# A change to a kernel

A Trainium2 kernel in Tile. Each change is traced through the code before it is run; then its result is given, and at the end why.

## The inputs

From the reference program:

~~~python
D_MODEL = 1024
BATCH = 1
SEQ = 256
DEPTH = 2
GRID_W = 64
CTX_LEN = 256
HEAD_DIM = 64
Q_BLOCK = 128
ROPE_THETA = 10000.0
EPS = 1e-6
N_EVEN = (DEPTH + 1) // 2
N_ODD = DEPTH // 2
A_WIDTH = D_MODEL // 2
A_GROUPS = A_WIDTH // HEAD_DIM
CHUNK = 128
B_HEADS = D_MODEL // (4 * HEAD_DIM)
B_WIDTH = B_HEADS * 2 * HEAD_DIM
E_SPLITS = (A_WIDTH, 2 * A_WIDTH, 2 * A_WIDTH + B_WIDTH, 2 * A_WIDTH + 2 * B_WIDTH)
E_IN = 2 * A_WIDTH + 3 * B_WIDTH
C_HEADS = (D_MODEL // 2) // HEAD_DIM
C_KV_HEADS = 2
C_GROUP = C_HEADS // C_KV_HEADS
C_WIDTH = C_HEADS * HEAD_DIM
C_KV_WIDTH = C_KV_HEADS * HEAD_DIM
D_WIDTH = D_MODEL // 2
D_BLOCKS = D_WIDTH // HEAD_DIM
CONV_W = 4
LRU_C = 8.0
O_SPLITS = (C_WIDTH, C_WIDTH + C_KV_WIDTH, C_WIDTH + 2 * C_KV_WIDTH, C_WIDTH + 2 * C_KV_WIDTH + D_WIDTH)
O_IN = C_WIDTH + 2 * C_KV_WIDTH + 2 * D_WIDTH
FFN_DIM = 2816
N_EXPERTS = 8
TOP_K = 2
kernel_name = 'hybrid_diffusion_gmlp_diffattn_gqa_rglru_moe'
~~~

The reference program's inputs, by name, type and shape:

~~~text
x: float32 [1, 256, 1024]
c: float32 [1, 1024]
ctx: float32 [1, 256, 1024]
c_ctx: float32 [1024]
w_mod: float32 [2, 1024, 6144]
b_mod: float32 [2, 6144]
norm_mix_g: float32 [2, 1024]
norm_ffn_g: float32 [2, 1024]
w_out: float32 [2, 1024, 1024]
e_w_in: float32 [1, 1024, 2560]
a_norm_g: float32 [1, 512]
a_ws: float32 [1, 8, 128, 128]
a_bs: float32 [1, 8, 128]
b_qnorm_g: float32 [1, 64]
b_knorm_g: float32 [1, 64]
b_lq1: float32 [1, 64]
b_lk1: float32 [1, 64]
b_lq2: float32 [1, 64]
b_lk2: float32 [1, 64]
b_subln_g: float32 [1, 128]
ffn_w1: float32 [1, 1024, 2816]
ffn_w3: float32 [1, 1024, 2816]
ffn_w2: float32 [1, 2816, 1024]
o_w_in: float32 [1, 1024, 1792]
c_qnorm_g: float32 [1, 64]
c_knorm_g: float32 [1, 64]
d_conv_w: float32 [1, 4, 512]
d_conv_b: float32 [1, 512]
d_wa: float32 [1, 2, 8, 64, 64]
d_ba: float32 [1, 2, 512]
d_wx: float32 [1, 2, 8, 64, 64]
d_bx: float32 [1, 2, 512]
d_lambda: float32 [1, 2, 512]
router_w: float32 [1, 1024, 8]
router_b: float32 [1, 8]
moe_w1: float32 [1, 8, 1024, 2816]
moe_w3: float32 [1, 8, 1024, 2816]
moe_w2: float32 [1, 8, 2816, 1024]
~~~

## The kernel

This version passes the check below. Parts that the changes do not touch are left out, as marked.

~~~python
# ... lines 1 to 4 stand in the diff
import concourse.bass as bass
import concourse.tile as tile
from concourse import mybir
from concourse.bass_utils import run_bass_kernel_spmd
F32 = mybir.dt.float32
F32R = mybir.dt.float32r
I32 = mybir.dt.int32
AF = mybir.ActivationFunctionType
# ... lines 13 to 16 left out
D = 1024
T = 256
FF = 2816
NE = 8
EPS = 1e-6
GRID_W = 64
# ... lines 23 to 37 stand in the diff
    cos = np.zeros((T, 64), np.float32)
    sin = np.zeros((T, 64), np.float32)
    for a, pos in enumerate((t // GRID_W, t % GRID_W)):
        ang = pos.astype(np.float32)[:, None] * freqs[None, :]
        for b, sgn in enumerate((1.0, -1.0)):
            o = a * 32 + b * 16
            cos[:, o:o + 16] = np.cos(ang)
            sin[:, o:o + 16] = sgn * np.sin(ang)
# ... lines 46 to 52 left out
    c[:, C_LOW:C_LOW + 64] = np.tril(np.ones((8, 8)), -1).reshape(1, 64)
    c[:, C_E:C_E + 8] = np.arange(8)
    c[:, C_CAP:C_CAP + 8] = np.array(CAPS) + 0.5
# ... lines 56 to 58 left out
def layout(inputs):
    a = {n: np.ascontiguousarray(np.asarray(v)) for n, v in inputs.items()}
    wr = a["router_w"][0].reshape(8, 128, NE).transpose(1, 0, 2).reshape(128, 64)
    vec = np.concatenate([a[n].reshape(-1, 128).T for n, _ in SMALL] + [wr], axis=1)
    brow = np.zeros((32, 512), np.float32)
    for q, (l, s) in enumerate(DEFERRED):
        for half in range(2):
            brow[q * 4 + half * 2:q * 4 + half * 2 + 2] = a["b_mod"][l, s * 1024 + half * 512:s * 1024 + half * 512 + 512]
    gone = [n for n, _ in SMALL if n != "norm_ffn_g"] + ["router_w"]
    return {**{n: v for n, v in a.items() if n not in gone}, "vec": np.ascontiguousarray(vec), "brow": brow, "cst": shape_constants()}
FILL = dict(
    k0=((0, 6),), v0=((0, 8),), va0=((0, 7),), ua0=((0, 9), (0, 4), (0, 5)), out0=(),
    ffn=((), ((0, 10),), ((0, 11),), ((1, 0), (1, 4)), ((1, 2), (1, 5)), ((1, 1), (1, 6)), ((1, 3), (1, 7)), ((1, 8), (1, 9)), ((1, 10), (1, 11))),
)
VEC = ((0, 9),)
DEFERRED = ((0, 2), (0, 5), (1, 2), (1, 3), (1, 4), (1, 5))
class Net:
    def __init__(self, tc, I, out):
        self.tc, self.nc, self.I, self.out = tc, tc.nc, I, out
# ... lines 78 to 83 stand in the diff
    def spawn(self, gen, delay=0):
        task = [delay, gen]
        self.tasks.append(task)
        if delay <= 0:
            self.advance(task)
# ... lines 89 to 93 left out
    def pump(self, n=1):
        for _ in range(n):
            for task in list(self.tasks):
                task[0] -= 1
                if task[0] <= 0:
                    self.advance(task)
    def drain(self):
        while self.tasks:
            self.pump()
    def pool(self, name, bufs=1, **k):
        return self.tc.tile_pool(name=name, bufs=bufs, reuse_waits="tile", **k)
    def ps(self, name="ps"):
        return self.pp.tile([128, 512], F32, tag="ps", name=name)
    def row(self, name="row", dt=F32):
        return self.rp.tile([128, 512], dt, tag="row", name=name)
    def split(self, hi, lo, src):
# ... lines 110 to 129 stand in the diff
            if w["raw"] is None:
                a, b = w["shape"]
                w["raw"] = self.wtile("raw", F32)[:, 0:a * b].rearrange("p (a b) -> p a b", a=a)
                for p0, p1, src in w["parts"]:
                    self.load = self.nc.sync.dma_start(w["raw"][p0:p1], src() if callable(src) else src)
            if w["split"] and splits > 0:
                splits -= 1
                if w["hl"] is None:
                    a, b = w["shape"]
                    hi, lo = (self.wtile(k, F32R)[:, 0:a * b].rearrange("p (a b) -> p a b", a=a) for k in ("whi", "wlo"))
                    nc, raw = self.nc, w["raw"]
                    nc.scalar.activation(hi, raw, AF.Copy)
                    n = 0 if self.share is None else int(self.share * b) // 32 * 32
                    nc.vector.tensor_tensor(lo[:, :, n:], raw[:, :, n:], hi[:, :, n:], op=ALU.subtract)
                    if n:
                        nc.gpsimd.tensor_tensor(lo[:, :, :n], raw[:, :, :n], hi[:, :, :n], op=ALU.subtract)
                    w["hl"] = (hi, lo)
    def W(self, key):
        w = self.plan[self.pos]
        assert w["key"] == key, (w["key"], key)
        self.ahead(None, 1 if w["split"] else 0)
        self.pos += 1
        self.last = w["raw"]
        return w["hl"] if w["split"] else w["raw"]
    def mm3(self, o, lh, ll, rh, rl, start, stop):
        mm = self.nc.tensor.matmul
        mm(o, lh, rh, start=start, stop=False)
        mm(o, lh, rl, start=False, stop=False)
        mm(o, ll, rh, start=False, stop=stop)
    def powm(self, out, ss, n):
        g = self.nc.gpsimd
        g.tensor_scalar(out, ss, 1.0 / n, EPS, op0=ALU.mult, op1=ALU.add)
        g.tensor_tensor(out, out, self.mhalf[:, 0:out.shape[-1]] if len(out.shape) == 2 else self.mhalf, op=ALU.pow)
    def setup(self):
        nc, I, es = self.nc, self.I, self.es
# ... lines 165 to 170 stand in the diff
        cp = self.cp
        vec = cp.tile([128, I["vec"].shape[1]], F32, name="vec")
        nc.sync.dma_start(vec, I["vec"])
        self.ahead(2, 0)
        cst = cp.tile([128, C_N], F32, name="cst")
        nc.sync.dma_start(cst[:, 0:C_ID + 128], I["cst"][:, 0:C_ID + 128])
        self.cst = cst
        self.ident = cst[:, C_ID:C_ID + 128]
        X = self.xp.tile([128, 4, D], F32, name="X")
        self.X = X
        for b in range(4):
            nc.sync.dma_start(X[:, b], I["ctx" if b > 1 else "x"][0, (b % 2) * 128:(b % 2 + 1) * 128])
# ... lines 183 to 188 left out
        self.rows = ExitStack()
        self.rp = self.rows.enter_context(self.pool("rows", bufs=11, side="right"))
# ... lines 191 to 246 left out
    def setup0(self, p):
        nc, I, cp, cst = self.nc, self.I, self.cp, self.cst
# ... lines 249 to 264 left out
        for i, nm in enumerate(("b_lq1", "b_lk1", "b_lq2", "b_lk2")):
# ... lines 266 to 275 left out
    def plan_mod(self, *chunks):
        for l, ci in chunks:
            for h in range(2):
                src = self.I["w_mod"][l, h * 512:(h + 1) * 512, ci * 512:(ci + 1) * 512]
                self.plan_w(("mod", l, ci, h), src.rearrange("(k p) f -> p k f", p=128), (4, 512), False)
    def mod_chunk(self, l, ci, delay=1):
        nc, I = self.nc, self.I
        s, half = ci // 2, ci % 2
        ps = self.ps("pmod")
        for h in range(2):
            raw = self.W(("mod", l, ci, h))
            for k in range(4):
                nc.tensor.matmul(ps[k * 32:k * 32 + 32], self.cv[:, h * 4 + k], raw[:, k], start=h == 0, stop=h == 1,
                                 tile_position=(0, 32 * k))
# ... lines 290 to 316 left out
        nc.vector.tensor_tensor(out, out, b.unsqueeze(2).broadcast_to([128, 4, 2]), op=ALU.add)
        return
        yield
    def mod_vec(self, p, l, ci, delay):
        v = self.nc.vector
        s, half = ci // 2, ci % 2
        acc = [p.tile([128, 512], F32, tag="macc", name="macc", bufs=4) for _ in range(1 if l == 1 and s > 1 else 2)]
        for h in range(2):
            raw = self.W(("mod", l, ci, h))
# ... lines 326 to 363 left out
    def mod_wide(self, pool, l, s, js=(0,), out=None, col=None):
# ... lines 365 to 369 left out
        for j in js:
            G = pool.tile([128, D], F32, tag="ga", name="ga", bufs=len(js)) if out is None else out
            src = d.rearrange("(a j) f -> j a f", j=2)[j]
            nc.sync.dma_start(G.rearrange("p (a f) -> p a f", a=2), src.partition_broadcast(128))
            Gs.append(G)
        if col is not None:
            src = d.rearrange("(a j) (k p) -> j p a k", j=2, p=128)[0]
# ... lines 377 to 379 left out
    def rms(self, b, scratch):
        nc = self.nc
        ss = self.mp.tile([128, 2], F32, tag="ss", name="ss", bufs=8)
        rs = self.mp.tile([128, 1], F32, tag="rs", name="rs", bufs=8)
# ... lines 384 to 388 left out
    def rstd(self, b, out):
        rs = self.rms(b, out)
        for i, o in enumerate(out):
            self.nc.vector.tensor_scalar(o, self.X[:, b, i * 512:(i + 1) * 512], rs, None, op0=ALU.mult)
    def norm_T(self, l, which, b, xn, k4):
# ... lines 394 to 400 left out
        pt = self.ps("ptn")
        t = self.row("nt")
        for i in range(4):
            cs = slice(i * 128, (i + 1) * 128)
# ... lines 405 to 414 left out
    def norm_block(self, l, which, b, ready=None):
# ... lines 416 to 422 left out
    def until(self, cond):
        while not cond():
            self.pump()
    def plan_rows(self, key, wsrc, n):
        nk = 2048 // n
        for h in range(8 // nk):
            self.plan_w((key, h), wsrc[h * nk * 128:(h + 1) * nk * 128].rearrange("(k p) f -> p k f", p=128), (nk, n))
    def rows_half(self, key, h, ps, blocks, n, w=None):
        nk = 2048 // n
# ... lines 432 to 442 left out
        ps = [self.ps() for _ in blocks]
# ... lines 444 to 460 left out
    def head_norm_rope(self, ps, nh, tabs, b, perm=False):
        nc = self.nc
        W = nh * 64
        t1, qn = self.row("t1")[:, 0:W], self.row("qn")[:, 0:W]
        ss = self.mp.tile([128, 8], F32, tag="hss", name="hss", bufs=4)[:, 0:nh]
        rs = self.mp.tile([128, 8], F32, tag="hrs", name="hrs", bufs=4)[:, 0:nh]
        v3 = lambda a: a.rearrange("p (h d) -> p h d", d=64)
        nc.scalar.activation(t1, ps, AF.Square)
        nc.vector.tensor_reduce(ss, v3(t1), axis=AX.X, op=ALU.add)
# ... lines 470 to 493 left out
        nc.scalar.activation(out, ps, AF.Copy, scale=0.5)
# ... lines 495 to 498 left out
    def split_evac(self, hi, lo, ps):
        self.nc.scalar.activation(hi, ps, AF.Copy)
        self.nc.vector.tensor_tensor(lo, ps, hi, op=ALU.subtract)
# ... lines 502 to 508 left out
        order = [h * 4 + k for h in halves for k in range(4)]
# ... lines 510 to 515 left out
        def mm(kk, b, ps, w):
            bs = slice(b * 128, (b + 1) * 128)
            self.mm3(ps, yT[0][:, kk, bs], yT[1][:, kk, bs], w[0][:, kk % 4], w[1][:, kk % 4], kk == order[0], kk == order[-1])
        y_tile(order[0])
        y_tile(order[1])
        ps = [self.ps() for _ in blocks]
        for i, kk in enumerate(order):
# ... lines 523 to 554 left out
        nk = (4 - kb0) * 128
        Ps, ss = [], []
# ... lines 557 to 570 left out
        pt = self.ps("pt")
        for kb in range(nk // 128):
            nc.tensor.transpose(pt[:, kb * 128:(kb + 1) * 128], Ps[0][:, kb * 128:(kb + 1) * 128], self.ident)
        PT = self.row("PT")
# ... lines 575 to 588 left out
        nc.vector.tensor_tensor(v3(yb), v3(po), r4.unsqueeze(2).broadcast_to([128, 4, 128]), op=ALU.mult)
        nc.gpsimd.tensor_tensor(v3(yb), v3(yb), self.sub.unsqueeze(1).broadcast_to([128, 4, 128]), op=ALU.mult)
    def startup(self, mp):
        nc = self.nc
        X4 = range(4)
        with self.pool("start") as p:
# ... lines 595 to 597 left out
            def turn(b, xn):
                for k4 in range(2):
                    pt = self.ps("ptn")
                    for i in range(4):
                        nc.tensor.transpose(pt[:, i * 128:(i + 1) * 128], xn[k4][:, i * 128:(i + 1) * 128], self.ident)
                    dst = xT[:, k4 * 4:k4 * 4 + 4, b * 128:(b + 1) * 128]
                    src = pt.rearrange("p (k t) -> p k t", k=4)
                    if k4:
                        nc.vector.tensor_copy(dst, src)
                    else:
                        nc.scalar.activation(dst, src, AF.Copy)
# ... lines 609 to 633 left out
            self.drain()
# ... lines 635 to 638 left out
            self.drain()
# ... lines 640 to 645 left out
    def layer0_mixer(self):
# ... lines 647 to 651 left out
        ps = self.startup(p)
        with self.pool("mix0b") as p:
# ... lines 654 to 685 left out
                    po = self.ps("po")
# ... lines 687 to 695 left out
                ss = self.mp.tile([128, 1], F32, tag="ss", name="ss", bufs=8)
                rs = self.mp.tile([128, 1], F32, tag="rs", name="rs", bufs=8)
# ... lines 698 to 729 left out
            self.drain()
# ... lines 731 to 745 left out
    def plan_ffn(self):
        I = self.I
        last = FF // 256 - 1
# ... lines 749 to 766 left out
                gh = p.tile([128, 2, 512], F32R, tag="gh", name="gh", bufs=2)
                gl = p.tile([128, 2, 512], F32R, tag="gl", name="gl", bufs=2)
                ws = [self.W(("ffn_w1", c)), None]
                parts = (slice(0, 256), slice(256, 512)) if c == 0 else (slice(0, 512),)
                po = {(f, m): self.ps("ph") for f in range(2) for m in range(2)} if c == 0 else {}
# ... lines 772 to 780 left out
                                po[f, m] = self.ps("ph")
# ... lines 782 to 794 left out
            def down(cs, gs):
                ws = [self.W(("ffn_w2", c)) for c in cs]
                steps = [(g, w, f) for g, w in zip(gs, ws) for f in range(2)]
                for b2 in range(2):
                    py = {(b, n): self.ps("py") for b in (0, 1) for n in (0, 1)}
                    for i, ((gh, gl), w, f) in enumerate(steps):
                        for b in range(2):
                            bs = slice((b2 * 2 + b) * 128, (b2 * 2 + b + 1) * 128)
                            for n in range(2):
                                ns = slice(n * 512, (n + 1) * 512)
                                self.mm3(py[b, n], gh[:, f, bs], gl[:, f, bs], w[0][:, f, ns], w[1][:, f, ns], i == 0, i == len(steps) - 1)
                            self.pump()
                        if b2 == 0 and i == 0:
                            self.ahead()
                    for (b, n), o in py.items():
                        ns = slice(n * 512, (n + 1) * 512)
                        y, x = Y[:, b2 * 2 + b, ns], self.X[:, b2 * 2 + b, ns]
                        if cs[0] == 0:
                            nc.vector.tensor_copy(y, o)
                        elif cs[-1] < last:
                            nc.vector.tensor_tensor(y, y, o, op=ALU.add)
                        else:
                            t = self.row("res")
                            nc.vector.tensor_tensor(t, o, G[b2][:, ns], op=ALU.mult)
                            nc.vector.tensor_tensor(x, x, t, op=ALU.add)
                            if n == 1:
                                self.spawn(self.norm_block(1, 0, b2 * 2 + b, self.ready))
# ... lines 822 to 837 left out
        for m, dst in enumerate((rs, ivs)):
# ... lines 839 to 894 left out
            pt = self.ps("pt")
# ... lines 896 to 914 left out
        for nm, c0 in (("q", 0), ("kv", 512), ("xr", 1280), ("g", 768)):
# ... lines 916 to 921 left out
    def layer1_mixer(self, p, yr):
# ... lines 923 to 928 left out
        ready = self.ready
        with ExitStack() as es:
# ... lines 931 to 940 left out
            R = lp.tile([128, 4, 2, 512], F32, name="R")
            rs = [R[:, :, d] for d in range(2)]
# ... lines 943 to 980 left out
            def attention():
                while not all((n, b) in ready for n in "qk" for b in range(2 if n == "q" else 4)):
                    yield 1
                for b in range(2):
                    po = self.ps("po")
# ... lines 986 to 996 left out
            def xr_proj():
                for c in range(2):
                    hi, lo = self.W(("xr", c))
                    for f in range(2):
                        t = c * 2 + f
                        cs = slice(f * 128, (f + 1) * 128)
# ... lines 1003 to 1016 left out
            def gate_proj():
                for c in range(2):
                    hi, lo = self.W(("g", c))
                    for f in range(2):
                        cs = slice(f * 128, (f + 1) * 128)
# ... lines 1022 to 1036 left out
            self.drain()
    def moe_consts(self, p):
        nc, v = self.nc, self.nc.vector
        AB = p.tile([128, 2, 8], F32, name="AB")
        self.BA = p.tile([128, 2, D], F32, tag="xt", name="BA", bufs=1)
        for i in range(2):
            self.mod_wide(None, 1, 3 + i, out=self.BA[:, i], col=AB[:, i])
        for half in range(2):
            gr = self.row("gr")
            cs = slice(half * 512, (half + 1) * 512)
# ... lines 1047 to 1058 left out
        self.pl = {}
        self.ss = p.tile([128, 2, 2], F32, name="ssr")
# ... lines 1061 to 1064 left out
    def ranks(self, t, out, x, n):
        v = self.nc.vector
        m = x.shape[1]
        gt = t.tile([128, m, n, n], F32, tag=f"gt{n}", name=f"gt{n}")
# ... lines 1069 to 1071 left out
        v.tensor_tensor(gt, a, b, op=ALU.is_gt)
        v.tensor_tensor(eq, a, b, op=ALU.is_equal)
        v.tensor_tensor(eq, eq, low.unsqueeze(1).broadcast_to([128, m, n, n]), op=ALU.mult)
        v.tensor_tensor(gt, gt, eq, op=ALU.add)
        v.tensor_reduce(out, gt, axis=AX.X, op=ALU.add)
    def moe_norm(self, b, c):
        nc, v = self.nc, self.nc.vector
        cs = slice(c * 512, (c + 1) * 512)
# ... lines 1080 to 1082 left out
        if c:
            rs = self.mp.tile([128, 1], F32, tag="rs", name="rs", bufs=8)
# ... lines 1085 to 1087 left out
        pt = self.ps("pth")
# ... lines 1089 to 1095 left out
            self.pl[b] = self.ps("pl")
# ... lines 1097 to 1100 left out
        pl = self.pl[b][:, 0:8]
        for k in range(4):
            nc.tensor.matmul(pl, xT[:, k * 128:(k + 1) * 128], self.wrA[:, c * 4 + k], start=c + k == 0, stop=c * 4 + k == 7)
        if c:
# ... lines 1105 to 1107 left out
            last = v.tensor_scalar(self.V[:, 4 + b], rank[:, 0], 1.5, None, op0=ALU.is_lt)
# ... lines 1109 to 1112 left out
    def route(self, p, t, first):
        nc, v = self.nc, self.nc.vector
        cst = self.cst
# ... lines 1116 to 1126 left out
        self.slot = p.tile([128, 2, 8], F32, name="slot")
# ... lines 1128 to 1136 left out
        R = t.tile([128, 7, 7], F32, name="R")
        v.tensor_tensor(R, rk.broadcast_to([128, 7, 7]), cst[:, C_E:C_E + 7].unsqueeze(2).broadcast_to([128, 7, 7]), op=ALU.is_equal)
        def order(n, dst, src):
            VR = self.row("VR")[:, 0:n * 49].rearrange("p (n a b) -> p n a b", n=n, a=7)
            v.tensor_tensor(VR, src[:, :, 1:8].unsqueeze(2).broadcast_to([128, n, 7, 7]), R.unsqueeze(1).broadcast_to([128, n, 7, 7]), op=ALU.mult)
            v.tensor_copy(dst[:, :, 0:1], src[:, :, 0:1])
            v.tensor_reduce(dst[:, :, 1:8], VR, axis=AX.X, op=ALU.add)
        order(6, S[:, 0:6], V)
        over = t.tile([128, 8], F32, name="over")
        v.tensor_tensor(over, S[:, 1], cst[:, C_CAP:C_CAP + 8], op=ALU.is_gt)
# ... lines 1147 to 1150 left out
        v.tensor_reduce(over[:, 0:1], over, axis=AX.X, op=ALU.max)
        v.tensor_copy(ints[:, 16:17], over[:, 0:1])
        self.ints = ints
        slots(slice(1, 8), S)
        mx = t.tile([128, 2], F32, name="mx")
        b8 = lambda a: a.unsqueeze(2).broadcast_to([128, 2, 8])
        v.tensor_reduce(mx, lg, axis=AX.X, op=ALU.max)
        v.tensor_tensor(lg, lg, b8(mx), op=ALU.subtract)
        nc.scalar.activation(lg, lg, AF.Exp)
        v.tensor_tensor(lg, lg, sel, op=ALU.mult)
        v.tensor_reduce(mx, lg, axis=AX.X, op=ALU.add)
        v.reciprocal(mx, mx)
# ... lines 1163 to 1399 stand in the diff
            for b in range(2):
                nc.scalar.activation(self.hh[:, b], self.X[:, 2 + b], AF.Copy)
# ... lines 1402 to 1430 stand in the diff
        for m in range(2):
            for b in range(2):
                cs = slice(m * 512, (m + 1) * 512)
                self.nc.sync.dma_start(self.out[0, b * 128:(b + 1) * 128, cs], self.X[:, b, cs])
    def build(self):
# ... lines 1436 to 1441 left out
        self.plan.append(q1)
        for nm, c0 in (("k0", 1536), ("v0", 2048), ("va0", 512), ("ua0", 0)):
            self.plan_rows(nm, w[:, c0:c0 + 512], 512)
            self.plan_mod(*FILL[nm])
        self.plan_out(0, (1, 0))
        self.plan_mod(*FILL["out0"])
# ... lines 1448 to 1454 stand in the diff
            ya, yb = self.layer0_mixer()
            self.layer0_out(ya, yb)
        self.ffn0()
        with self.pool("yr", bufs=4) as yp:
            yr = [yp.tile([128, 512], F32, tag="row", name="yr") for _ in range(4)]
            self.share = None
            with self.pool("mix1") as p:
                self.layer1_mixer(p, yr)
            with self.pool("moea") as p, self.pool("ga1") as gp, self.pool("moew") as wx:
                self.pa = p
                self.rows.close()
# ... lines 1466 to 1472 stand in the diff
                    def y_tile(t):
                        if t < 4:
                            pt = self.ps()[:, 0:256]
                            for b in range(2):
                                nc.tensor.transpose(pt[:, b * 128:(b + 1) * 128], yr[b][:, t * 128:(t + 1) * 128], self.ident)
                            self.split_evac(yT[0][:, t], yT[1][:, t], pt)
                        else:
                            self.split(yT[0][:, t], yT[1][:, t], yr[t // 2][:, (t % 2) * 256:(t % 2 + 1) * 256])
                    self.out_proj(1, y_tile, yT, range(2), (1, 0), G, lambda b, c: self.spawn(self.moe_norm(b, c)))
                    self.drain()
                self.rows.close()
# ... lines 1484 to 1488 left out
def kernel(**inputs):
    arrs = layout(inputs)
    nc = bacc.Bacc("TRN2", target_bir_lowering=False, num_devices=1)
    I = {n: nc.dram_tensor(f"in_{n}_dram", a.shape, mybir.dt.from_np(a.dtype), kind="ExternalInput").ap() for n, a in arrs.items()}
    out = nc.dram_tensor("out_0_dram", (1, T, D), F32, kind="ExternalOutput").ap()
# ... lines 1494 to 1497 left out
~~~

## The check

Each version is built for the chip and then run in the instruction-level simulator with its race detector on. The run must end, and the outputs must be finite and agree with the reference within bounds. A version can fail by a data race, a semaphore race, a deadlock, NaN or inf, wrong values, a read of memory that it has not written, or a refusal by the build. The simulator fills memory that was never written with NaN and refuses most reads of bytes that still belong to an earlier tile. Tile gives a tile its slot at its first write; tiles of one tag take their slots in the order in which the code first writes them, while other ready work may be reordered; a deadlock over slots is found when the kernel is built. The race detector takes semaphore waits and drains, with what follows from them, as order. Queue order serves between TensorE's matmuls and transposes, except in the row-tile case below; on another engine it does not order a compute instruction's write after an earlier compute instruction's read, whatever the distance. It also counts as data races, when nothing orders them, two engines on one PSUM bank and 32-partition quadrant, reads included; two matmuls from different row tiles of one tiling mode into one bank and quadrant; and two Pool instructions in which different Q7 cores both read or both write the same 16 partitions, the cores being counted from each operand's start partition. A wait on an engine's compute instruction covers its earlier compute instructions. Most reads of SBUF or PSUM bytes last written under another tensor's name are refused, padding included.

## Change 1, to the kernel above

~~~diff
--- before.py
+++ after.py
@@ -1,4 +1,5 @@
 import math
+from collections import deque
 from contextlib import ExitStack, nullcontext
 import numpy as np
 import concourse.bacc as bacc
@@ -23,15 +24,24 @@
 LAM_INIT = 0.8 - 0.6 * math.exp(0.0)
 C_ID, C_TRI, C_IOTA, C_IOTA2, C_COS, C_SIN, C_Z, C_Z1, C_LOW, C_E, C_CAP = 0, 128, 256, 384, 512, 640, 768, 832, 896, 960, 968
 C_N = 976
-CAPS = (128, 192, 128, 128, 128, 64, 64, 64)
+GROUPS = (1, 5, 3, 3, 3, 2, 2, 2)
+CAPS = tuple(32 * g for g in GROUPS)
+BUNDLES = (
+    (((0, 0),) * 4,),
+    (tuple((1, g) for g in range(4)), ((1, 4), (2, 0), (2, 1), (2, 2))),
+    (((5, 0), (5, 1), (6, 0), (6, 1)),),
+    (((3, 0), (3, 1), (3, 2), (4, 0)), ((4, 1), (4, 2), (7, 0), (7, 1))),
+)
+LEFT = (7, 3, 5, 3, 1, 2, 1, 1)
+EXTRA = 6
+CHUNKS = ((0, 1024), (1024, 1024), (2048, 768))
 LRU_GROUPS = ((0, 1), (2, 3))
-STEPS = (0,) * 6 + (5, 5, 1, 5, 5, 1, 5, 5, 1, 6, 6, 1, 6, 6, 1, 7, 7, 1, 6) + (2,) * 6 + (6,) + (3,) * 6 + (7,) + (4,) * 6 + (7,) * 3
 def shape_constants():
     c = np.zeros((128, C_N), np.float32)
     c[:, C_ID:C_ID + 128] = np.eye(128)
     c[:, C_TRI:C_TRI + 128] = np.triu(np.ones((128, 128)), 1)
     c[:, C_IOTA:C_IOTA + 128] = np.arange(128)
-    c[:, C_IOTA2:C_IOTA2 + 128] = np.arange(128) % 64
+    c[:, C_IOTA2:C_IOTA2 + 128] = np.arange(128) % 32
     half = 16
     freqs = np.float32(10000.0) ** (-np.arange(half, dtype=np.float32) / np.float32(half))
     t = np.arange(T)
@@ -78,6 +88,7 @@
         self.es = ExitStack()
         self.cnt = {}
         self.xw = None
+        self.ring = deque()
         self.share = self.after = None
         self.tasks = []
         self.plan, self.pos = [], 0
@@ -110,20 +121,28 @@
         a = self.nc.scalar.activation(hi, src, AF.Copy)
         return a.ins, self.nc.vector.tensor_tensor(lo, src, hi, op=ALU.subtract).ins
     def extra_weights(self, pool, raw, split, last=None):
-        self.xw = (pool, raw, split) if pool is not None else None
+        if pool is None:
+            self.ring = deque(x for x in self.ring if x[0] is self.wp)
+            self.xw = None
+        else:
+            self.ring.extendleft([(pool, "raw", raw)] * raw)
+            self.xw = (pool, raw, split)
         self.xend = 1 << 30 if last is None else 1 + max(i for i, w in enumerate(self.plan) if w["key"] == last)
     def wtile(self, kind, dt):
-        base = 3 if kind == "raw" else 2
-        more = 0 if self.xw is None else self.xw[1 if kind == "raw" else 2]
+        if kind == "raw":
+            pool, tag, bufs = self.ring[0]
+            self.ring.rotate(-1)
+            return pool.tile([128, 2048], dt, tag=tag, name="raw", bufs=bufs)
+        more = 0 if self.xw is None else self.xw[2]
         i = self.cnt[kind] = self.cnt.get(kind, -1) + 1
-        own = i % (base + more) < base
-        return (self.wp if own else self.xw[0]).tile([128, 2048], dt, tag=kind, name=kind, bufs=base if own else more)
+        own = i % (2 + more) < 2
+        return (self.wp if own else self.xw[0]).tile([128, 2048], dt, tag=kind, name=kind, bufs=2 if own else more)
     def plan_w(self, key, src, shape, split=True):
         parts = src if isinstance(src, list) else [(0, 128, src)]
         self.plan.append(dict(key=key, parts=parts, shape=shape, split=split, raw=None, hl=None))
     def ahead(self, raws=None, splits=None):
         more = self.xw or (None, 0, 0)
-        raws = 3 + more[1] if raws is None else raws
+        raws = len(self.ring) if raws is None else raws
         splits = 1 + more[2] if splits is None else splits
         end = self.pos + raws if self.xw is None else min(self.pos + raws, self.xend)
         for w in self.plan[self.pos:end]:
@@ -165,6 +184,7 @@
         self.cp = es.enter_context(self.pool("const"))
         self.xp = es.enter_context(self.pool("xres"))
         self.wp = es.enter_context(self.pool("weights"))
+        self.ring.extend([(self.wp, "raw", 3)] * 3)
         self.mp = es.enter_context(self.pool("small", bufs=2))
         self.dp = es.enter_context(self.pool("dram", space=bass.MemoryType.DRAM))
         self.pp = es.enter_context(self.pool("psum", bufs=8, space=PSUM))
@@ -1163,237 +1183,229 @@
         v.tensor_tensor(gate, lg, b8(mx), op=ALU.mult)
         order(2, S[:, 6:8], gate)
         self.gate_s = S[:, 6:8]
-    def spare(self, kind):
-        i = self.cnt[kind] = self.cnt.get(kind, -1) + 1
-        o = i % 3 * 512 if kind == "x" else 1536 + i % 2 * 256
-        return self.X[:, 2:4].rearrange("p b d -> p (b d)")[:, o:o + (512 if kind == "x" else 256)]
-    def dispatch(self, p, r, base, light, out):
+    def dispatch(self, p, quad, X, out):
         nc, v = self.nc, self.nc.vector
-        n = 64 if light else 128
+        alone = quad[0] == quad[1]
         P = p.tile([128, 2, 128], F32R, tag="P1h", name="P1h", bufs=2)
-        iota = self.cst[:, (C_IOTA2 if light else C_IOTA):][:, 0:128]
+        runs = []
+        for s, (r, g) in enumerate(quad):
+            if runs and runs[-1][0] == r:
+                runs[-1][3] += 32
+            else:
+                runs.append([r, 32 * g, 32 * s, 32])
         with self.tc.issue_after(self.after) if self.after is not None else nullcontext():
-            for b in range(2):
-                v.tensor_scalar(P[:, b], iota, float(base), self.slot[:, b, r:r + 1], op0=ALU.add, op1=ALU.is_equal)
+            for r, base, c, n in runs:
+                iota = self.cst[:, (C_IOTA2 if alone else C_IOTA):][:, 0:n]
+                for b in range(2):
+                    v.tensor_scalar(P[:, b, c:c + n], iota, float(base), self.slot[:, b, r:r + 1], op0=ALU.add, op1=ALU.is_equal)
         yield 1
         rows = []
         for m in range(2):
             pg = self.ps("pg")
             for i, (src, b) in enumerate(((self.hh, 0), (self.hl, 0), (self.hh, 1), (self.hl, 1))):
-                nc.tensor.matmul(pg[0:n], P[:, b, 0:n], src[:, b, m * 512:(m + 1) * 512], start=i == 0, stop=i == 3)
+                nc.tensor.matmul(pg, P[:, b], src[:, b, m * 512:(m + 1) * 512], start=i == 0, stop=i == 3)
             g = self.row("g")
-            nc.scalar.activation(g[0:n], pg[0:n], AF.Copy)
+            if m:
+                v.tensor_copy(g, pg)
+            else:
+                nc.scalar.activation(g, pg, AF.Copy)
             rows.append(g)
         yield 1
-        if light:
-            X = self.spare("x").rearrange("p (k t) -> p k t", k=8)
-        else:
-            X = self.pa.tile([128, 2, 8, 128], F32R, tag="xt", name="xt", bufs=1)
-        nk = 512 // n
-        for k0 in range(0, 8, nk):
+        for m in range(2):
             pg = self.ps("pgt")
-            for k in range(nk):
-                kk = k0 + k
-                nc.tensor.transpose(pg[:, k * n:(k + 1) * n], rows[kk // 4][0:n, (kk % 4) * 128:(kk % 4 + 1) * 128], self.ident[0:n, 0:n])
-            flat = lambda a: a.rearrange("p k t -> p (k t)")
-            if light:
-                nc.scalar.activation(flat(X), pg, AF.Copy)
+            for k in range(4):
+                nc.tensor.transpose(pg[:, k * 128:(k + 1) * 128], rows[m][:, k * 128:(k + 1) * 128], self.ident)
+            dst = X[:, m * 4:m * 4 + 4].rearrange("p k t -> p (k t)")
+            if m:
+                v.tensor_copy(dst, pg)
             else:
-                self.split_evac(flat(X[:, 0, k0:k0 + nk]), flat(X[:, 1, k0:k0 + nk]), pg)
+                nc.scalar.activation(dst, pg, AF.Copy)
         yield 1
         pt = self.ps("ptd")
         for b in range(2):
             nc.tensor.transpose(pt[:, b * 128:(b + 1) * 128], P[:, b].bitcast(F32), self.ident)
         for b in range(2):
-            nc.tensor.matmul(pt[:, 256:257], P[:, b].bitcast(F32), self.gate_s[:, b, r:r + 1], start=b == 0, stop=b == 1)
-        PT = p.tile([128, 2, 128], F32R, tag="PT1h", name="PT1h", bufs=4)
+            nc.tensor.matmul(pt[:, 256:264], P[:, b].bitcast(F32), self.gate_s[:, b], start=b == 0, stop=b == 1)
+        PT = p.tile([128, 2, 128], F32, tag="PT1h", name="PT1h", bufs=4)
         gs = p.tile([128, 1], F32, tag="gs", name="gs", bufs=4)
         v.tensor_copy(PT, pt[:, 0:256].rearrange("p (b t) -> p b t", b=2))
-        after = v.tensor_copy(gs, pt[:, 256:257])
-        if r == 0:
+        if len(runs) == 1:
+            after = v.tensor_copy(gs, pt[:, 256 + runs[0][0]:257 + runs[0][0]])
+        else:
+            for s, (r, _) in enumerate(quad):
+                ss = slice(s * 32, s * 32 + 32)
+                after = v.tensor_copy(gs[ss], pt[ss, 256 + r:257 + r])
+        if self.after is None:
             self.after = after.ins
-        out["light" if light else "full"] = (X, PT, gs)
+        out.append((X, PT, gs))
     def moe_src(self, nm, r, rows, cols):
         def src():
             w = self.I[nm][0, 0:1] if r == 0 else self.I[nm][0, bass.ds(self.eidx[r], 1)]
             return w[:, rows, cols].rearrange("o (k p) f -> p (o k) f", p=128)
         return src
     @staticmethod
-    def moe_jobs(order):
-        return {r: (r, 0 if CAPS[r] >= 128 else None, CAPS[r] - 64 if CAPS[r] % 128 else None) for r in order}
-    @staticmethod
-    def moe_steps(jobs, order):
-        seen, steps = {}, []
-        for r in order:
-            c0 = seen.get(r, 0)
-            seen[r] = c0 + 512
-            steps.append((*jobs[r], c0, min(512, FF - c0)))
-        return steps
-    def plan_moe(self, steps):
-        for t in range(len(steps) + 1):
-            if t < len(steps):
-                r, full, light, c0, n = steps[t]
-                nk = 2048 // n
-                for h in range(8 // nk):
-                    for nm in ("moe_w1", "moe_w3"):
-                        self.plan_w((nm, r, c0, h), self.moe_src(nm, r, slice(h * nk * 128, (h + 1) * nk * 128), slice(c0, c0 + n)),
-                                    (nk, n), full is not None)
-            if t > 0:
-                r, full, light, c0, n = steps[t - 1]
-                for j in range(n // 256):
-                    self.plan_w(("moe_w2", r, c0, j), self.moe_src("moe_w2", r, slice(c0 + j * 256, c0 + (j + 1) * 256), slice(0, D)),
-                                (2, 1024), full is not None)
-    def experts(self, p, steps, started=None):
+    def moe_phases(bundles):
+        n = len(bundles) * len(CHUNKS)
+        yield "up", 0, 0
+        yield "up", 0, 1
+        for t in range(1, n):
+            yield "up", t, 0
+            yield "down", t - 1, 0
+            yield "up", t, 1
+        yield "down", n - 1, 0
+    def plan_moe(self, tag, bundles):
+        for kind, t, m in self.moe_phases(bundles):
+            bundle = bundles[t // len(CHUNKS)]
+            c0, n = CHUNKS[t % len(CHUNKS)]
+            rs = sorted({r for quad in bundle for r, _ in quad})
+            for i in range(4 if kind == "up" else n // 256):
+                for r in rs:
+                    if kind == "up":
+                        src = self.moe_src(("moe_w1", "moe_w3")[m], r, slice(i * 256, (i + 1) * 256), slice(c0, c0 + n))
+                        self.plan_w((tag, kind, t, m, i, r), src, (2, n), False)
+                    else:
+                        src = self.moe_src("moe_w2", r, slice(c0 + i * 256, c0 + (i + 1) * 256), slice(0, D))
+                        self.plan_w((tag, kind, t, m, i, r), src, (2, D), False)
+    def experts(self, p, tag, bundles, started=None):
         nc, v = self.nc, self.nc.vector
         mm = nc.tensor.matmul
-        halves = (slice(0, 64), slice(64, 128))
-        wide = (slice(0, 512), slice(512, 1024))
-        D_ = {step[0]: {} for step in steps}
-        D_.update(started or {})
-        def start(t):
-            r, full, light, c0, _ = steps[t]
-            if c0 > 0 or r in (started or {}):
+        nch = len(CHUNKS)
+        ready = {0: started} if started is not None else {}
+        acc, st = {}, {}
+        def start(b):
+            if b in ready or b >= len(bundles):
                 return
-            if full is not None:
-                self.spawn(self.dispatch(p, r, full, False, D_[r]))
-            if light is not None:
-                self.spawn(self.dispatch(p, r, light, True, D_[r]))
-        def first(r, c0, n):
-            d = D_[r]
-            full, light = d.get("full"), d.get("light")
-            nk = 2048 // n
-            ph = [self.ps("ph") for _ in range(2)] if full else None
-            pl = self.ps("pl") if light else None
-            for h in range(8 // nk):
-                raws = []
-                for m, nm in enumerate(("moe_w1", "moe_w3")):
-                    w = self.W((nm, r, c0, h))
-                    raws.append(self.last)
-                    if full:
-                        for k in range(nk):
-                            kk = h * nk + k
-                            self.mm3(ph[m][:, 0:n], full[0][:, 0, kk], full[0][:, 1, kk], w[0][:, k], w[1][:, k], kk == 0, kk == 7)
-                            if k % 2 == 1:
-                                self.pump()
-                            if k == 1:
-                                self.ahead()
+            ready[b] = []
+            n = len(bundles[b])
+            X = self.pa.tile([128, n, 8, 128], F32, tag="xt" if n > 1 else "xq", name="xt", bufs=1)
+            for q, quad in enumerate(bundles[b]):
+                self.spawn(self.dispatch(p, quad, X[:, q], ready[b]))
+        def products(quad, outs, lhs, w, n, first, last):
+            if quad[0] == quad[1]:
+                for s in range(n // 256):
+                    ss = slice(s * 32, s * 32 + 32)
+                    mm(outs[0][ss, 0:256], lhs[:, ss], w[quad[0][0]][:, s * 256:(s + 1) * 256], start=first, stop=last, tile_position=(0, s * 32))
+                return
+            for h in range(len(outs)):
+                cs = slice(h * 512, min(n, h * 512 + 512))
+                if quad[0][0] == quad[3][0]:
+                    mm(outs[h][:, 0:cs.stop - cs.start], lhs, w[quad[0][0]][:, cs], start=first, stop=last)
+                    continue
+                for s, (r, _) in enumerate(quad):
+                    ss = slice(s * 32, s * 32 + 32)
+                    mm(outs[h][ss, 0:cs.stop - cs.start], lhs[:, ss], w[r][:, cs], start=first, stop=last, tile_position=(0, s * 32))
+        def parts(quad, n):
+            return [256] if quad[0] == quad[1] else [min(512, n - c) for c in range(0, n, 512)]
+        def experts_of(bundle):
+            return sorted({r for quad in bundle for r, _ in quad})
+        def up(t, m):
+            b, (c0, n) = t // nch, CHUNKS[t % nch]
+            bundle = bundles[b]
+            ph = [[self.ps("ph") for _ in parts(quad, n)] for quad in bundle]
+            for i in range(4):
+                w = {r: self.W((tag, "up", t, m, i, r)) for r in experts_of(bundle)}
+                for k in range(2):
+                    kk = i * 2 + k
+                    for q, quad in enumerate(bundle):
+                        products(quad, ph[q], ready[b][q][0][:, kk], {r: x[:, k] for r, x in w.items()}, n, kk == 0, kk == 7)
+                        self.pump()
+                self.ahead()
+            if m == 0:
+                st[t] = [[p.tile([128, 512], F32, tag="silu", name="silu", bufs=4) for _ in x] for x in ph]
+            for q, quad in enumerate(bundle):
+                for h, wd in enumerate(parts(quad, n)):
+                    s, o = st[t][q][h][:, 0:wd], ph[q][h][:, 0:wd]
+                    if m == 0:
+                        nc.scalar.activation(s, o, AF.Silu)
                     else:
-                        self.ahead()
-                if light:
-                    for k in range(nk):
-                        kk = h * nk + k
-                        for m in range(2):
-                            mm(pl[halves[m], 0:n], light[0][:, kk], raws[m][:, k], start=kk == 0, stop=kk == 7)
+                        v.tensor_tensor(s, s, o, op=ALU.mult)
+        def turn(t):
+            b, (c0, n) = t // nch, CHUNKS[t % nch]
+            hid = []
+            for q, quad in enumerate(bundles[b]):
+                g = p.tile([128, 8, 128], F32, tag="gt", name="gt", bufs=2)
+                for h, wd in enumerate(parts(quad, n)):
+                    pt = self.ps("ptg")
+                    for f in range(wd // 128):
+                        nc.tensor.transpose(pt[:, f * 128:(f + 1) * 128], st[t][q][h][:, f * 128:(f + 1) * 128], self.ident)
+                    dst = g[:, h * 4:h * 4 + wd // 128].rearrange("p f t -> p (f t)")
+                    if h:
+                        v.tensor_copy(dst, pt[:, 0:wd])
+                    else:
+                        nc.scalar.activation(dst, pt[:, 0:wd], AF.Copy)
+                    yield 1
+                hid.append(g)
+            st[t] = hid
+        def down(t):
+            b, (c0, n) = t // nch, CHUNKS[t % nch]
+            bundle = bundles[b]
+            py = [[self.ps("py") for _ in parts(quad, D)] for quad in bundle]
+            for i in range(n // 256):
+                w = {r: self.W((tag, "down", t, 0, i, r)) for r in experts_of(bundle)}
+                for f in range(2):
+                    ff = i * 2 + f
+                    for q, quad in enumerate(bundle):
+                        g = st[t][q]
+                        if quad[0] == quad[1]:
+                            s = ff // 2
+                            lhs = g[:, ff % 2, s * 32:s * 32 + 32].unsqueeze(1).broadcast_to([128, 4, 32])
+                            for s in range(4):
+                                ss = slice(s * 32, s * 32 + 32)
+                                mm(py[q][0][ss, 0:256], lhs[:, s], w[quad[0][0]][:, f, s * 256:(s + 1) * 256], start=ff == 0, stop=ff == n // 128 - 1, tile_position=(0, s * 32))
+                        else:
+                            products(quad, py[q], g[:, ff], {r: x[:, f] for r, x in w.items()}, D, ff == 0, ff == n // 128 - 1)
                         self.pump()
-            st = {}
-            if full:
-                s = self.row("silu")
-                nc.scalar.activation(s[:, 0:n], ph[0][:, 0:n], AF.Silu)
-                v.tensor_tensor(s[:, 0:n], s[:, 0:n], ph[1][:, 0:n], op=ALU.mult)
-                st["full"] = s
-            if light:
-                s = self.row("silu")
-                lo64, up64 = halves
-                nc.scalar.activation(s[up64, 0:n], pl[lo64, 0:n], AF.Silu)
-                v.tensor_tensor(s[up64, 0:n], s[up64, 0:n], pl[up64, 0:n], op=ALU.mult)
-                st["light"] = s
-            return st
-        def turn(st, n):
-            if "full" in st:
-                s = st["full"]
-                pt = self.ps("ptg")
-                for f in range(n // 128):
-                    nc.tensor.transpose(pt[:, f * 128:(f + 1) * 128], s[:, f * 128:(f + 1) * 128], self.ident)
-                gh = p.tile([128, 512], F32R, tag="gth", name="gth", bufs=2)
-                gl = p.tile([128, 512], F32R, tag="gtl", name="gtl", bufs=2)
-                self.split_evac(gh[:, 0:n], gl[:, 0:n], pt[:, 0:n])
-                st["g"] = (gh, gl)
-            if "light" in st:
-                s = st["light"]
-                up64 = halves[1]
-                pt = self.ps("ptg")
-                for f in range(n // 128):
-                    nc.tensor.transpose(pt[:, f * 64:(f + 1) * 64], s[up64, f * 128:(f + 1) * 128], self.ident[up64, up64])
-                gf = self.spare("g")
-                v.tensor_copy(gf[:, 0:n // 2], pt[:, 0:n // 2])
-                st["gf"] = gf
-            st["turned"] = True
-            return
-            yield
-        def second(r, c0, n, st):
-            d = D_[r]
+                self.ahead()
             if c0 == 0:
-                d["py"] = [self.ps("py") for _ in range(2)] if "full" in d else None
-                d["pz"] = self.ps("pz") if "light" in d else None
-            assert st.get("turned")
-            for j in range(n // 256):
-                w = self.W(("moe_w2", r, c0, j))
-                raw = self.last
-                for f in range(2):
-                    ff = j * 2 + f
-                    a, z = c0 == 0 and ff == 0, c0 + n == FF and ff == n // 128 - 1
-                    if "full" in d:
-                        gh, gl = (g[:, ff * 128:(ff + 1) * 128] for g in st["g"])
-                        for m in range(2):
-                            self.mm3(d["py"][m], gh, gl, w[0][:, f, wide[m]], w[1][:, f, wide[m]], a, z)
-                        self.pump()
-                    if "light" in d:
-                        for m in range(2):
-                            mm(d["pz"][halves[m]], st["gf"][:, ff * 64:(ff + 1) * 64], raw[:, f, wide[m]], start=a, stop=z)
-                        self.pump()
-                    if f == 0:
-                        self.ahead()
-        def scaled(y, gs, parts):
-            t = self.row("y")
-            for ps, cs in parts:
-                v.scalar_tensor_tensor(t[ps], y[ps], gs[ps], self.G2[ps, cs], op0=ALU.mult, op1=ALU.mult)
-            return t
-        def scatter(m, PT, y):
-            for b in range(2):
-                po = self.ps("po")
-                mm(po, PT[:, b].bitcast(F32), y, start=True, stop=True)
-                acc = self.X[:, b, wide[m]]
-                v.tensor_tensor(acc, acc, po, op=ALU.add)
-        def finish(r):
-            d = D_[r]
-            if "full" in d:
-                _, PT, gs = d["full"]
-                ys = [scaled(d["py"][m], gs, [(slice(0, 128), wide[m])]) for m in range(2)]
+                acc[b] = [p.tile([128, 2, 512], F32, tag="yacc", name="yacc", bufs=3) for _ in bundle]
+            for q, quad in enumerate(bundle):
+                for h, wd in enumerate(parts(quad, D)):
+                    y, o = acc[b][q][:, h, 0:wd], py[q][h][:, 0:wd]
+                    if c0 == 0:
+                        nc.scalar.activation(y, o, AF.Copy)
+                    else:
+                        v.tensor_tensor(y, y, o, op=ALU.add)
+        def finish(b):
+            for q, quad in enumerate(bundles[b]):
+                _, PT, gs = ready[b][q]
+                y = acc[b][q]
+                if quad[0] == quad[1]:
+                    z = p.tile([128, 2, 512], F32, tag="yacc", name="yacc", bufs=3)
+                    nc.gpsimd.memset(z, 0.0)
+                    for s in range(4):
+                        ss, cs = slice(s * 32, s * 32 + 32), slice(s * 256, s * 256 + 256)
+                        v.scalar_tensor_tensor(z[ss, s // 2, s % 2 * 256:s % 2 * 256 + 256], y[ss, 0, 0:256], gs[ss], self.G2[ss, cs], op0=ALU.mult, op1=ALU.mult)
+                    y = z
+                else:
+                    for m in range(2):
+                        v.scalar_tensor_tensor(y[:, m], y[:, m], gs, self.G2[:, m * 512:(m + 1) * 512], op0=ALU.mult, op1=ALU.mult)
                 yield 2
                 for m in range(2):
-                    scatter(m, PT, ys[m])
-                    yield 1
-            if "light" in d:
-                _, PT, gs = d["light"]
-                y = scaled(d["pz"], gs, zip(halves, wide))
-                yield 2
-                for m in range(2):
-                    scatter(m, PT[halves[m]], y[halves[m]])
-                    yield 1
+                    for b2 in range(2):
+                        po = self.ps("po")
+                        mm(po, PT[:, b2], y[:, m], start=True, stop=True)
+                        x = self.X[:, b2, m * 512:(m + 1) * 512]
+                        v.tensor_tensor(x, x, po, op=ALU.add)
+                        yield 1
         start(0)
-        self.until(lambda: D_[steps[0][0]])
-        prev = None
-        for t in range(len(steps) + 1):
-            if t < len(steps):
-                r, _, _, c0, n = steps[t]
-                if t + 1 < len(steps):
-                    start(t + 1)
-                st = first(r, c0, n)
-                self.share = None
-                cur = (r, c0, n, st)
-                self.spawn(turn(st, n), 2)
+        for kind, t, m in self.moe_phases(bundles):
+            b, c = divmod(t, nch)
+            if kind == "up":
+                if c == 0 and m == 0:
+                    self.until(lambda: len(ready[b]) == len(bundles[b]))
+                if c == 1 and m == 0:
+                    start(b + 1)
+                up(t, m)
+                if m == 1:
+                    self.spawn(turn(t), 1)
             else:
-                cur = None
-                self.drain()
-            if prev:
-                second(*prev)
-                if prev[1] + prev[2] == FF:
-                    self.spawn(finish(prev[0]))
-            prev = cur
+                self.until(lambda: not isinstance(st[t][0], list))
+                down(t)
+                if c == nch - 1:
+                    self.spawn(finish(b))
         self.drain()
     def moe(self, gp):
         nc = self.nc
-        steps = self.moe_steps(self.moe_jobs(STEPS), STEPS)
         with self.pool("moeb") as p:
             self.hh = p.tile([128, 2, D], F32R, name="hh")
             self.hl = p.tile([128, 2, D], F32R, name="hl")
@@ -1402,29 +1414,30 @@
                 for h in range(2):
                     hs = slice(h * 512, (h + 1) * 512)
                     last = (nc.vector if b else nc.gpsimd).tensor_tensor(self.hl[:, b, hs], self.X[:, 2 + b, hs], self.hh[:, b, hs].bitcast(F32), op=ALU.subtract)
-            zero = {}
+            zero = []
             def gate2():
                 yield 16
                 self.G2, = self.mod_wide(gp, 1, 5)
+            def first():
+                X = self.pa.tile([128, 8, 128], F32, tag="xq", name="xt", bufs=1)
+                self.spawn(self.dispatch(p, BUNDLES[0][0], X, zero))
             with self.pool("route") as t:
-                self.route(self.pa, t, lambda: self.spawn(self.dispatch(p, *steps[0][0:2], False, zero)))
+                self.route(self.pa, t, first)
             self.spawn(gate2())
+            self.ring.extendleft([(self.wp, kind, 2) for kind in ("whi", "wlo") for _ in range(2)])
             with self.tc.issue_after(last.ins):
                 self.ahead()
-            self.experts(p, steps, {0: zero})
+            self.experts(p, 0, BUNDLES, zero)
             self.store()
-            self.after = None
             any_over = nc.values_load(self.ints[0:1, 16:17], min_val=0, max_val=1)
             with self.tc.If(any_over > 0):
                 for r in range(NE):
-                    if r == 4:
-                        continue
                     over = nc.values_load(self.ints[0:1, 8 + r:9 + r], min_val=0, max_val=1)
                     with self.tc.If(over > 0):
+                        bundles = (tuple(tuple((r, g + j) for j in range(4)) for g in range(GROUPS[r], GROUPS[r] + LEFT[r], 4)),)
                         self.after = None
-                        steps = self.moe_steps({r: (r, CAPS[r], None)}, (r,) * 6)
-                        self.plan_moe(steps)
-                        self.experts(p, steps)
+                        self.plan_moe(1 + r, bundles)
+                        self.experts(p, 1 + r, bundles)
                 self.store()
             self.extra_weights(None, 0, 0)
     def store(self):
@@ -1448,7 +1461,7 @@
         self.plan_ffn()
         self.plan_in1()
         self.plan_out(1, (1, 0))
-        self.plan_moe(self.moe_steps(self.moe_jobs(STEPS), STEPS))
+        self.plan_moe(0, BUNDLES)
         self.setup()
         self.ready0, self.ready = set(), set()
         with ExitStack() as self.es2:
@@ -1466,7 +1479,7 @@
                 self.rp = self.rows.enter_context(self.pool("rows1", bufs=7, side="right"))
                 with self.pool("yT1", side="right") as yp1:
                     yT = [yp1.tile([128, 8, 256], F32R, name="y1" + s) for s in "hl"]
-                    self.extra_weights(wx, 7, 1)
+                    self.extra_weights(wx, EXTRA, 0)
                     self.share = 0.5
                     G = self.mod_wide(gp, 1, 2)
                     self.moe_consts(p)
~~~

### Trace

1. The hunks in order.
 - Constants: CAPS becomes 32·GROUPS = (32,160,96,96,96,64,64,64). BUNDLES, LEFT, EXTRA and CHUNKS appear, and C_IOTA2 becomes `% 32`.
 - Net: `ring` of (pool, tag, bufs). `wtile("raw")` takes `ring[0]` and rotates, and `ahead` counts `len(self.ring)`.
 - setup: three wp "raw" entries in the ring.
 - dispatch: quads of 32-slot groups, one P of 128 columns, X in plain F32, PT in F32, gates in columns 256:264.
 - plan_moe and experts: phases up/down over three chunks (1024, 1024, 768), column tiles of 32, tags silu 4, gt 2, yacc 3.
 - moe: `first` allocates tag "xq", four whi/wlo entries join the ring, and the overflow loop covers every r.
 - build: `extra_weights(wx, EXTRA, 0)`.

2. Is every token covered? LEFT adds up to 8,8,8,6,4,4,3,3 groups. Whether ranks 1 to 7 are sorted by falling count is in left-out lines. If they are, 512 assignments give at most 170 for rank 3, 128 for rank 4, 102 for rank 5, 85 for rank 6 and 73 for rank 7. Six, four, four, three and three groups hold these, and eight groups hold 256 tokens.

3. Do plan and use agree? `plan_moe` walks `moe_phases`, then i, then sorted r, with keys (tag, kind, t, m, i, r). `up` asks (tag,"up",t,m,i,r) for i in 0..3, and `down` asks (tag,"down",t,0,i,r) for i in range(n//256), in the same order. The assert in `W` holds. Widths are 2·1024 = 2048 and 2·768 = 1536, within the 2048 of a raw tile.

4. Can the ring lock up? It holds 6 wx, 3 wp and 4 whi/wlo entries, 13 in all, and each tag's bufs matches its number of entries. Bundle 3 holds three experts (3, 4, 7) at once. With pos = p, the first `W` covers p..p+12. The second plans p+13 into the slot of p, whose matmuls come later in the code. That DMA waits for those matmuls, which need only p, p+1 and p+2, all loaded on earlier turns. No cycle arises.

5. Space. wx goes from 7+1+1 to 6 tiles of 8 KiB, which is −24 KiB. In moeb, gth and gtl (8 KiB) go, while silu 4·2, gt 2·4 and yacc 3·4 KiB come, which is +20 KiB. xq adds 4 KiB in pa, and xt stays 2·8·128·4 = 8 KiB. The net is zero, so the sum does not grow. The absolute total rests on left-out lines.

6. Slots over the bundles. xq serves bundles 0 and 2, and xt serves BA and bundles 1 and 3. `start(b + 1)` runs at chunk 1 of b, so xt for bundle 3 is asked for during bundle 2, after bundle 1's last `up`. For yacc, y0 and z come first, then two for bundle 1. The second of these reuses y0, whose `scalar_tensor_tensor` readers are issued before `yield 2`. For silu, `turn(t)` takes one step per part (at most four) and `up(t+1, 0)` pumps at least eight times before its silu tiles are written. These allocations are sound.

7. Dispatch for quad ((0,0),)*4. There is one run [0,0,0,128] and iota is arange % 32, so P repeats the 32 slots four times. Transposes and the gate matmul share bank pt in disjoint columns. `start` clears bits and not data, per the Trainium skill's "PSUM — Partial Sum Buffer", so the transposed columns stay. gs reads column 256+0, which was written. For a mixed quad, `gs[ss]` and `pt[ss, 256 + r]` both start at 32s, which is legal for VectorE.

8. Column tiles. `tile_position=(0, s * 32)` with `outs[0][ss, ...]` puts each group in its own quadrant of one bank, all with row tile 0. Two row tiles never meet in one bank. Each quadrant has its own first matmul with `start`, and zero regions go by quadrant, so no group clears another.

9. `up` for bundle 0, by hand. `parts(quad, n)` returns `[256]` whatever n is, so ph is one bank.
 - t=0, n=1024: `for s in range(n // 256)` gives s = 0..3, partitions 0..127, columns 0:256. `nc.scalar.activation(s, o, AF.Silu)` with `o = ph[q][h][:, 0:wd]` reads 128 partitions × 256 columns, all written.
 - t=1: the same.
 - t=2, CHUNKS[2] = (2048, 768): n // 256 = 3, so s = 0, 1, 2. The writes cover partitions 0..95 only.
 Does anything write partitions 96..127 of this ph tile? The only writers are the calls `products(quad, ph[q], ...)`, and its alone branch returns after the loop. There is no memset. kk from 0 to 7 repeats the same three tiles.

10. Who reads them? After the loop at t=2, m=0, the activation reads `ph[0][0][:, 0:256]` with no partition limit, quadrant 3 included. At m=1 `v.tensor_tensor(s, s, o, op=ALU.mult)` does the same with a second bank. The pool "psum" has 8 banks under one tag "ps", and dozens of tiles have passed through it by then: pg, pgt, ptd, ph of t=0 and t=1, py of down(0), and everything from layers 0 and 1. Most of those wrote all 128 partitions, so bytes 0..1023 of partitions 96..127 hold another tile's data. The check refuses such a read.

11. Is the garbage dropped later? In `down(2)`, ff runs 0..5 and s = ff // 2 is at most 2, so `g[:, ff % 2, s * 32:s * 32 + 32]` takes only columns 0..95. The arithmetic would not use quadrant 3. But the refused read is the activation itself, which comes earlier, so that does not save it.

12. Other reads of partial tiles. `down` in the alone branch writes all four s for 256 columns at every ff, so py is whole. `finish` reads `y[ss, 0, 0:256]`, which was written, and z is zeroed by `nc.gpsimd.memset(z, 0.0)` in SBUF. For n=768 in mixed or single-expert quads, parts are [512, 256] and full matmuls or four column tiles write all 128 partitions. Only bundle 0, chunk 2 is short.

13. Operands. Stationary `lhs[:, s]` of the broadcast view is [128, 32] with unit step. fp32 weights meet fp32 X and g. P and hh/hl are both F32R. The outputs lie in PSUM. Nothing here would stop the build.

14. Weighing. Slots, ring, order of PSUM groups and operands close on printed lines. The remaining fault is the unwritten quadrant 3 of ph at t=2 of bundle 0, read by the Silu activation over 128 partitions. It depends on no schedule and lies on the main path, before the overflow branch. The forecast is a refused read of bytes that still belong to an earlier PSUM tile.

Verdict before the run: it reads memory that it has not written, or goes out of bounds (chance of passing: 8 in 100).

### Result

The version read memory that it had not written, or went out of bounds.

~~~text
RuntimeError: Attempt to read data for psum tensor ph_6908 (id: 391) accessed memory that's potentially conflicting with
  - pgt_6750 (line 117, 
~~~

## Trying a fix

Step 9 found this fault: `ph_6908` fits the bank whose partitions 96..127 stay unwritten at t=2 of bundle 0, and `pgt_6750`, a dispatch tile made at line 117 in `ps`, likely held it before. The message is cut there. The repair must write that quadrant or keep the reads off it.

~~~diff
--- before.py
+++ after.py
@@ -1283,7 +1283,7 @@
         def products(quad, outs, lhs, w, n, first, last):
             if quad[0] == quad[1]:
-                for s in range(n // 256):
-                    ss = slice(s * 32, s * 32 + 32)
-                    mm(outs[0][ss, 0:256], lhs[:, ss], w[quad[0][0]][:, s * 256:(s + 1) * 256], start=first, stop=last, tile_position=(0, s * 32))
+                for s in range(4):
+                    ss, c = slice(s * 32, s * 32 + 32), s * 256 % n
+                    mm(outs[0][ss, 0:256], lhs[:, ss], w[quad[0][0]][:, c:c + 256], start=first, stop=last, tile_position=(0, s * 32))
                 return
             for h in range(len(outs)):
~~~

With n = 768 the fourth column tile now repeats columns 0:256, so the activation, the product and the transposes in `turn` all read 128 written, finite partitions. `down(2)` takes only columns 0..95 of the transposed tile, so the copy never reaches the result. With n = 1024 nothing changes. No tile or byte is added, only eight matmuls in each of two phases. The remaining risk is a later fault in the mixed bundles or the overflow branch. Chance of passing: 77 in 100.

The patched version passed the check.

The pass confirms that the unwritten quadrant was the only fault the check objected to; the patched version was not run on a chip. The patch cures the fault: every partition that the activation and the product read is now written. It gives up no overlap and no part of the change, at the price of sixteen extra matmuls whose results are dropped. No other printed place shows the slip: `down` already writes four column tiles.

## Why change 1 failed

The deciding rule comes from the check's text: most reads of bytes last written under another tensor's name are refused, the Silu activation's here among them, whether or not the value is used. Before the change, the chunk width n in `first` bounded only columns: the partitions of `ph` and `pl` came whole or from `halves`, so a short chunk left none unwritten.

On a chip the numbers would very likely survive (not run): for ff 0..5 `down` takes columns 0..95 of `g`, so the stale quadrant is dropped. It likely holds finite leftovers of an earlier tile, and a transpose against the identity leaves them in columns 96..127.

The trace in hindsight. The cause was found before the run. Step 9 decided it, and step 10 followed the unrestricted read to the refusal. Recounted: ring 6 + 3 + 4 = 13; space −24 + 20 + 4 = 0 KiB; s = ff // 2 at most 2. Step 2 rested on the unseen sorting of the ranks, and step 5 left the absolute total open. The patched version leaves the ring, the slots, the coverage and the pools unchanged, so its pass settles the doubts on space and slot deadlock as far as the check goes. Step 11 rightly saw that the stale values are not used.

To carry over. When a loop bound derived from a chunk width also decides how many partitions get written, run it for the short last chunk and compare with the partitions that each later read takes.
